# A change to a kernel

A Trainium2 kernel in raw Bass. Each change is traced through the code before it is run; then its result is given, and at the end why.

## The inputs

From the reference program:

~~~python
D_MODEL = 1024
BATCH = 1
SEQ = 256
DEPTH = 2
GRID_W = 64
CTX_LEN = 256
N_MIXERS = 2
HEAD_DIM = 64
DA_HEADS = D_MODEL // (2 * HEAD_DIM)
NA_HEADS = D_MODEL // HEAD_DIM
NA_WIN_ROWS = 8
NA_WIN_COLS = 16
D_FF = ((8 * D_MODEL + 3 * 256 - 1) // (3 * 256)) * 256
ROPE_THETA = 10000.0
Q_BLOCK = 128
EPS = 1e-6
DEPTH_2 = 1
D_CONV = D_MODEL
CONV_WIDTH = 3
MLA_HEADS = 8
QK_NOPE = 128
QK_ROPE = 64
V_HEAD = 128
Q_LORA = 256
KV_LORA = 128
MEM_LEN = 256
MEM_HEADS = 4
MEM_HEAD_DIM = D_MODEL // MEM_HEADS
N_EXPERTS = 16
EXPERT_FF = 1024
CAPACITY_FACTOR = 2
IN_COLS = 3 * D_CONV + Q_LORA + KV_LORA + QK_ROPE + 2 * D_MODEL
_drawn_inputs = setup_inputs
def setup_inputs(seed=0):
    out = dict(first_inputs(seed))
    for name, value in second_inputs(seed + 1).items():
        if name != "x":
            out[name + "_2"] = value
    return out
def setup_inputs(seed=0):
    import zlib
    import numpy as np
    out = dict(_drawn_inputs(seed))
    spreads = {}
    factors = {'norm_mix': 2.88,
     'da_lambda_q1': 4.303,
     'da_lambda_k1': 8.0,
     'da_subln': 3.575,
     'na_rpb': 8.0,
     'norm_mix_g_2': 2.962,
     'conv_b_2': 5.307,
     'q_norm_g_2': 8.0,
     'kv_norm_g_2': 8.0,
     'b_gate_2': 5.979,
     'norm_mem_g_2': 8.0,
     'norm_memkv_g_2': 8.0,
     'norm_moe_g_2': 3.894,
     'norm_final_g_2': 2.828}
    for name, (base, spread) in spreads.items():
        noise = np.random.default_rng([zlib.crc32(name.encode()), seed]).standard_normal(out[name].shape)
        drawn = base * np.exp(spread * noise) if base else spread * noise
        out[name] = __import__('jax').numpy.asarray(drawn.astype(out[name].dtype))
    for name, factor in factors.items():
        out[name] = (out[name] * factor).astype(out[name].dtype)
    return out
~~~

## The kernel

This version passes the check below. Parts that the changes do not touch are left out, as marked.

~~~python
from contextlib import ExitStack
import itertools
import numpy as np
import concourse.bass as bass
from concourse import mybir
F32 = mybir.dt.float32
I32 = mybir.dt.int32
U32 = mybir.dt.uint32
ALU = mybir.AluOpType
ACT = mybir.ActivationFunctionType
AX = mybir.AxisListType
P = 128
D = 1024
KC = D // P
# ... lines 15 to 28 left out
NE = 16
CAP = 2 * LAT // NE
SLOTS = 8
EXPERT_SLOTS = 6
AHEAD = 1
BEHIND = 4
UNIT = KC * P
# ... lines 36 to 39 left out
DOUBLE = 2 * UNIT
FOURFOLD = 4 * UNIT
# ... lines 42 to 82 left out
def plan():
    stages = [
# ... lines 85 to 106 left out
        Stage("experts", None, 0, 0, "D"),
# ... lines 108 to 111 left out
        s.u0, s.c0, s.a0, s.d0, s.k0 = unit, chunk, a, d, k
# ... lines 113 to 130 left out
        self.eng, self.sem, self.n = eng, sem, 0
    def link(self, ins):
        self.n += 1
        ins.then_inc(self.sem, 1)
        self.eng.wait_ge(self.sem, self.n)
def diffusion_moe_kernel(nc, t, out):
    st = plan()
    ctx = ExitStack()
    with ctx:
        def sb(name, shape, dt=F32):
            return ctx.enter_context(nc.sbuf_tensor(name, shape, dt))
        def sem(name):
            return ctx.enter_context(nc.semaphore(name))
# ... lines 144 to 168 left out
        ps = ctx.enter_context(nc.psum_tensor("ps", [P, 8, 512], F32))
# ... lines 170 to 179 left out
        lat = slice(CTX, TOK)
# ... lines 181 to 280 left out
        for j in range(6):
            over = [i for i in range(SLOTS) if (memo0 + i) % SLOTS * WIDE < (j + 1) * DOUBLE
                    and (memo0 + i) % SLOTS * WIDE + UNIT > j * DOUBLE]
            ring_needs.append((memo0 + max(over) + 1, j))
        ring_needs.sort()
        expert_ring = [aux[:, 3072:7168]] + [ring_all[:, j * FOURFOLD:(j + 1) * FOURFOLD] for j in range(3)]\
            + [xn[:, :, :].rearrange("p k t -> p (k t)"), halves[:, :, :, :].rearrange("p a k t -> p (a k t)")]
        assert len(expert_ring) == EXPERT_SLOTS
        experts = {n: t[n].rearrange("(u a) p d -> u (a p d)", a=4).rearrange("u (p x) -> u p x", p=P)
                   for n in ("gate", "up", "down")}
        turned_banks = ((4, 5), (0, 6))
        hs = aux[:, 0:2048].rearrange("p (s d) -> p s d", s=2)
        sel = aux[:, 2048:3072].rearrange("p (s n) -> p s n", s=2)
        first_gate = work[:, 0:DOUBLE]
# ... lines 295 to 297 left out
        affT = work[0:NE, 4640:4896]
        top = work[0:NE, 4896:4928]
# ... lines 300 to 306 left out
        xe = aux[:, 11264:11776].rearrange("p (k n) -> p k n", k=KC)
# ... lines 308 to 316 left out
        unread = work[:, 0:DOUBLE]
# ... lines 318 to 326 left out
        s_eland = [sem(f"expert_unit_landed_{i}") for i in range(EXPERT_SLOTS)]
# ... lines 328 to 330 left out
        s_used = sem("unit_used")
# ... lines 332 to 393 left out
        s_gl = sem("last_product_of_group")
        s_zh = sem("second_columns_of_mixed_rows")
        s_zt = sem("mixed_rows_turned")
        s_zsb = sem("mixed_rows_turned_in_sbuf")
        s_moe = sem("moe_pe")
        s_seed = sem("tokens_in_output_sums")
        s_moeD = sem("moe_vector")
        s_moeA = sem("moe_scalar")
        s_sg = sem("expert_silu")
        s_he = sem("expert_hidden")
        s_xe = sem("expert_tokens")
        s_gx = sem("expert_gates_staged")
        s_tokd = sem("token_diagonals")
        s_tokr = sem("token_row_in_psum")
        s_psel = sem("choices_of_next_pair")
        s_gath = sem("tokens_of_next_pair")
        s_pair = sem("choice_of_pair")
        s_hturn = sem("expert_hidden_turned")
        s_hT = sem("expert_hidden_turned_in_sbuf")
        s_ye = sem("expert_out_in_sbuf")
        s_scat = sem("expert_out_scattered")
        s_ssq = sem("output_squares")
        s_res = sem("later_output_rows")
# ... lines 417 to 422 stand in the diff
        s_outr = sem("output_rstd")
        s_wout = sem("weighted_output_rows")
        s_out = sem("output_stored")
        c_dve = sem("vector_steps")
        norms = [
            ("nmem", memT, memG, KC, LAT, "memkv", 0, None),
            ("n0", hT, xn[:, :, :], KC, TOK, "mix0", 0, 0),
            ("suba", xn[:, 0:4, :], xn[:, 0:4, :], 4, TOK, "subln", 2, None),
            ("subb", xn[:, 4:8, :], xn[:, 4:8, :], 4, TOK, "subln", 2, None),
            ("n1c", halves[:, 0], xn[:, :, 0:CTX], KC, CTX, "ffn0", 0, 1),
            ("n1l", h2, xn[:, :, lat], KC, LAT, "ffn0", 0, 1),
            ("n2c", halves[:, 0], xn[:, :, 0:CTX], KC, CTX, "mix1", 0, 2),
            ("n2l", h2, xn[:, :, lat], KC, LAT, "mix1", 0, 2),
            ("n3", h2, x2, KC, LAT, "ffn1", 0, 3),
            ("nfm", h2, x2, KC, TOK, "final", 0, None),
            ("nq", u[:, 24:26, :], u[:, 24:26, :], 2, LAT, "qn", 1, None),
            ("nkv", u[:, 26:27, :], u[:, 26:27, :], 1, LAT, "kvn", 2, None),
            ("nq2", h2, x2, KC, LAT, "mem", 0, None),
            ("nmoe", h2, xn[:, :, lat], KC, LAT, "moe", 0, None),
        ]
        NORM, nd, na, nsq = {}, 0, 0, [0, 0]
        for n, (name, src, dst, nk, T, g, inv, m) in enumerate(norms):
            NORM[name] = dict(n=n, src=src, dst=dst, nk=nk, T=T, g=g, inv=inv, m=m, n0=nd, a0=na)
# ... lines 446 to 537 left out
        def _(sp):
            sp.dma_start(cols[:, :], t["cols"]).then_inc(s_mem, 16)
            sp.dma_start(memT, t["memT"]).then_inc(s_mem, 16)
            def stream(src, u0, off, n, width):
                full = n // SLOTS if n > 3 * SLOTS and u0 >= SLOTS else 0
                def load(i, j):
                    s = (u0 + j) % SLOTS
                    if u0 + j >= SLOTS or not isinstance(i, int):
                        sp.wait_ge(s_used, i * SLOTS + (u0 + j - SLOTS + 1))
                    sp.dma_start(ring[:, s, 0:width], src[i * SLOTS + (off + j)]).then_inc(s_land[s], 16)
                if full:
                    with sp.Fori(0, full) as i:
# ... lines 550 to 553 left out
            def early_units(a, b):
                for j in range(a, b):
                    sp.dma_start(early[j], experts["down"][2 * (j % 2) + j // 2]).then_inc(s_early, 16)
            for s in st.values():
                if s.name == "memo":
                    sp.wait_ge(s_used, st["mix"].u0 + 8)
                    early_units(0, 3)
                if s.name == "memk":
                    stream(t["memkv"], 0, 0, 1, UNIT)
                    sp.dma_start(cond[:, :, :], t["cond"]).then_inc(s_small, 16)
                    sp.dma_start(cst[:, :], t["consts"]).then_inc(s_small, 16)
                    stream(t["memkv"], 1, 1, 4, UNIT)
                    sp.dma_start(halves[:, 0], t["ctxT"]).then_inc(s_x, 16)
                    sp.dma_start(h2, t["xT"]).then_inc(s_x, 16)
# ... lines 568 to 570 left out
            sp.wait_ge(s_osb, JOBS["mem"][3])
            early_units(3, EARLY)
            def second_gate_block(b):
                a = DOUBLE + 512 * b
                sp.dma_start(second_gate[b], experts["gate"][0][:, a:a + 512]).then_inc(s_gate1, 16)
            for b in range(3):
                second_gate_block(b)
            u0 = st["experts"].u0
            def half_of_first(n, h):
                part, j = divmod(n + AHEAD, 4)
                j = (0, 2, 3, 1)[j] if part == 0 else j
                cut = slice(DOUBLE * h, DOUBLE * h + DOUBLE)
                sp.dma_start(expert_ring[n][:, cut], experts[("gate", "up")[part]][2 * (j % 2) + j // 2][:, cut])\
# ... lines 584 to 587 left out
            for need, j in ring_needs:
                sp.wait_ge(s_used, need)
                half_of_first(1 + j // 2, j % 2)
            sp.wait_ge(s_part, NORM["nmoe"]["n"] + 1)
            sp.dma_start(first_gate, experts["gate"][0][:, 0:DOUBLE]).then_inc(s_gate0, 16)
            sp.wait_ge(s_moe, 1)
            second_gate_block(3)
            sp.wait_ge(s_moe, 4)
            half_of_first(4, 0)
            half_of_first(4, 1)
            sp.wait_ge(s_seed, 1)
            half_of_first(5, 1)
            def last_units(i, base, pair):
                rows = "p (a d) -> p a d"
                for h in range(2):
                    cut = slice(DOUBLE * h, DOUBLE * h + DOUBLE)
                    for e in range(2):
                        n = base + 8 + e
                        if h == 0:
                            sp.wait_ge(s_used, i * 12 + (u0 + n - EXPERT_SLOTS + 1))
                        sp.dma_start(expert_ring[n % EXPERT_SLOTS][:, cut],
                                     experts["down"][i * 4 + 4 * pair + 2 * e][:, cut])\
                          .then_inc(s_second if h else s_eland[n % EXPERT_SLOTS], 16)
                for e in range(2):
                    n = base + 10 + e
                    sp.wait_ge(s_used, i * 12 + (u0 + n - EXPERT_SLOTS + 1))
                    sp.dma_start(expert_ring[n % EXPERT_SLOTS][:, 0:DOUBLE],
                                 experts["down"][i * 4 + 4 * pair + 2 * e + 1][:, 0:DOUBLE]).then_inc(s_third, 16)
                for h in range(2):
                    for e in range(2):
                        n = base + 10 + e
                        half = slice(512 * h, 512 * h + 512)
                        sp.dma_start(expert_ring[n % EXPERT_SLOTS].rearrange(rows, a=4)[:, 2:4, half],
                                     experts["down"][i * 4 + 4 * pair + 2 * e + 1].rearrange(rows, a=4)[:, 2:4, half])\
                          .then_inc(s_llast if h else s_eland[n % EXPERT_SLOTS], 16)
            def pair_units(i, base, pair, parts, last=False):
                for part, name in enumerate(parts):
                    for j in range(4):
                        n = 4 * part + j
                        if base + n < EXPERT_SLOTS and base < 0 or last and n >= 8:
                            continue
                        slot = (base + n) % EXPERT_SLOTS
# ... lines 630 to 636 stand in the diff
            last_units(NE // 2 - 2, 8 - AHEAD, 1)
            for h in range(2):
                for q in range(2):
                    sp.wait_ge((s_resA, s_res)[q], h + 1)
                    sp.dma_start(out[q][:, 512 * h:512 * h + 512],
                                 otok[:, q, 512 * h:512 * h + 512]).then_inc(s_out, 16)
            sp.wait_ge(s_out, 64)
        @block.gpsimd
        def _(pool):
            pool.dma_start(lamv[:, :, :].rearrange("p a b -> p (a b)"),
                           bass.AP(t["lam"].tensor, 0, [[0, P], [1, 4 * HD]])).then_inc(s_lamin, 16)
            pool.wait_ge(s_scond, 1)
            pool.dma_start(wr[:, :, 0:NE], t["wr"]).then_inc(s_bias, 16)
            pool.wait_ge(s_mem, 32)
            for n in range(MOD_UNITS):
                (l, g), part, k = MOD_GROUPS[n // 16], n // 8 % 2, n % 8
                if n >= 3:
                    pool.wait_ge(s_mused, 2 * (n - 2))
                if n == MOD_EARLY:
                    pool.wait_ge(s_osb, JOBS["da"][3])
                pool.dma_start(mod_unit(n), t[f"ada{l}"][16 * g + 2 * k + part]).then_inc(s_mland[n % 3], 16)
            pool.wait_ge(s_mred, len(MOD_GROUPS))
            pool.wait_ge(s_used, st["down0h"].u0)
            table = HEADS * RPB_R * RPB_C
# ... lines 661 to 682 left out
        def _(pe):
# ... lines 684 to 692 left out
            def bank_free(s, i, c, per=0):
# ... lines 694 to 697 left out
                elif s.owner == "AD":
                    base, sm = (s.a0, s_freeA) if c % 2 == 0 else (s.d0, s_freeD)
                    pe.wait_ge(sm, i * (per // 2) + (base + c // 2 - 2 + 1))
# ... lines 701 to 704 left out
            def bank(s, c):
                return (s.c0 + c) % 4
            def computed(s, c, mm):
                if s.raises(c)[0] == "used":
                    mm.then_inc(s_used, s.share[1])
                else:
                    mm.then_inc(s_chunk, 1)
            def rows(s, rhs, T, nk=KC, per_chunk=1, ready=None, between=None, straight=False):
# ... lines 713 to 716 left out
                def unit(i, j):
# ... lines 718 to 721 left out
                    for k in range(kper):
                        kk = part * kper + k
                        if ready and j < per_chunk:
                            pe.wait_ge(ready[0], ready[1] + kk)
                        mm = pe.matmul(ps[:, bank(s, c), 0:T], ring[:, slot(s.u0, j), k * P:(k + 1) * P], rhs(kk),
                                       start=kk == 0, stop=kk == nk - 1)
                    mm.then_inc(s_used, 1)
# ... lines 729 to 738 left out
            def seven(s, ready=None, between=None, lead=True):
# ... lines 740 to 745 left out
                def parts(m):
                    b = pair_bank(s, m)
                    gate, up = ring[:, slot(s.u0, 2 * m), 0:UNIT], ring[:, slot(s.u0, 2 * m + 1), 0:UNIT]
                    return gate, up, ps[:, b, 0:LAT], ps[:, b + 1, 0:LAT], ps[:, b + 1, LAT:TOK], ps[:, b + 2, 0:LAT], \
                        ps[:, b + 2, LAT:TOK]
                def first(m):
                    gate, up, p1, p6, p7, p4, p5 = parts(m)
# ... lines 753 to 759 left out
                    for k in range(4):
                        if m == 0 and ready:
                            pe.wait_ge(ready[0], ready[1] + k)
                        mm = pe.matmul(p1, gate[:, k * P:(k + 1) * P], xn[:, k, 0:CTX], start=k == 0, stop=False,
                                       skip_group_check=True)
                    mm.then_inc(s_p1, 1)
                def second(m):
                    gate, up, p1, p6, p7, p4, p5 = parts(m)
                    pe.wait_ge(s_p1sb, order(s, m) + 1)
                    for k in range(4, KC):
                        if m == 0 and ready:
                            pe.wait_ge(ready[0], ready[1] + k)
                        mm = pe.matmul(p1, gate[:, k * P:(k + 1) * P], xn[:, k, 0:CTX], start=False, stop=k == KC - 1,
                                       skip_group_check=True)
                    mm.then_inc(s_p2, 1)
                def others(m):
                    gate, up, p1, p6, p7, p4, p5 = parts(m)
# ... lines 777 to 786 left out
                    product(m, p7, up[:, 0:512], lambda k: T3[:, k, :]).then_inc(s_pq, 1)
                    if m >= 2 + s.plain:
                        pe.wait_ge(*later_done(s, m - 2))
                    product(m, p4, up[:, 512:UNIT], lambda k: T4[:, k, :])
# ... lines 791 to 794 left out
                def last(m):
                    gate, up, p1, p6, p7, p4, p5 = parts(m)
# ... lines 797 to 801 left out
                    mm.then_inc(s_used, 2)
# ... lines 803 to 812 left out
                if s.plain:
                    early, late = slice(0, CTX), lat
# ... lines 815 to 821 left out
                    plain(1, 1, late).then_inc(s_used, 2)
# ... lines 823 to 836 left out
            def seven_narrow(s, tokens, ready, clear, between=None):
                T1, T2, T3, T4 = token_sums[s.name]
                early, later = slice(0, P), slice(P, LAT)
# ... lines 840 to 845 left out
                def parts(m):
                    b = pair_bank(s, m)
                    gate, up = ring[:, slot(s.u0, 2 * m), 0:UNIT], ring[:, slot(s.u0, 2 * m + 1), 0:UNIT]
                    return gate, up, ps[:, b, 0:P], ps[:, b + 1, 0:P], ps[:, b + 1, P:LAT], ps[:, b + 2, 0:P], \
                        ps[:, b + 2, P:LAT]
                def first(m):
                    gate, up, p1, p6, p7, p4, p5 = parts(m)
# ... lines 853 to 857 left out
                    for k in range(4):
                        if m == 0:
                            pe.wait_ge(ready[0], ready[1] + k)
                        mm = pe.matmul(p1, gate[:, k * P:(k + 1) * P], tokens[:, k, early], start=k == 0, stop=False,
                                       skip_group_check=True)
                    mm.then_inc(s_p1, 1)
                def second(m):
                    gate, up, p1, p6, p7, p4, p5 = parts(m)
                    pe.wait_ge(s_p1sb, order(s, m) + 1)
                    for k in range(4, KC):
                        if m == 0:
                            pe.wait_ge(ready[0], ready[1] + k)
                        mm = pe.matmul(p1, gate[:, k * P:(k + 1) * P], tokens[:, k, early], start=False,
                                       stop=k == KC - 1, skip_group_check=True)
                    mm.then_inc(s_p2, 1)
                def others(m):
                    gate, up, p1, p6, p7, p4, p5 = parts(m)
# ... lines 875 to 883 left out
                    product(p7, up[:, 0:512], lambda k: T3[:, k // 2, k % 2, :]).then_inc(s_pq, 1)
                    if m >= 2:
                        pe.wait_ge(*later_done(s, m - 2))
                    product(p4, up[:, 512:UNIT], lambda k: T4[:, k // 2, k % 2, :])
                    product(p5, S1, lambda k: T1[:, k // 2, k % 2, :], first=False, last=False).then_inc(s_pq, 1)
                def last(m):
                    gate, up, p1, p6, p7, p4, p5 = parts(m)
                    S4 = weight_sums[s.name][m % 2][2]
                    pe.wait_ge(s_up, order(s, m) + 1)
                    product(p5, S4, lambda k: tokens[:, 4 + k, later], first=False).then_inc(s_used, 2)
# ... lines 894 to 906 left out
            def seven_down(s, between):
                def tokens_of(half, sl):
                    return lambda k: hid[:, 11 * half + k, sl]
                early, late = slice(0, CTX), lat
# ... lines 911 to 938 left out
                def others(m):
# ... lines 940 to 947 left out
                    product(ps[:, b + 2, LAT:TOK], sums("S4"), tokens_of(1, late), first=False).then_inc(s_used, 4)
# ... lines 949 to 965 left out
            def narrow_down(s, before):
                T1, T2, T3, T4 = token_sums[s.name]
                early, later = slice(0, P), slice(P, LAT)
# ... lines 969 to 993 left out
                def others(m):
# ... lines 995 to 1001 left out
                    product(ps[:, b + 1, 0:P], sums(S2), sums(T2)).then_inc(s_used, 1)
# ... lines 1003 to 1008 left out
                    product(ps[:, b + 2, 0:P], unit(m, 3), sums(T4)).then_inc(s_used, 3)
# ... lines 1010 to 1052 left out
            def tokens(s, lhs, order, after=None, inside=None):
                seen = -1
                for c, (g, q) in enumerate(order):
# ... lines 1056 to 1061 left out
                    for k in range(KC):
                        if inside and (c, k) in inside:
                            inside[c, k]()
                        mm = pe.matmul(ps[:, bank(s, c), 0:512], lhs(k, q),
# ... lines 1066 to 1109 left out
            def first_heads(s):
                def part(c, ks):
                    for k in ks:
# ... lines 1113 to 1115 left out
                        mm = pe.matmul(ps[:, bank(s, c), :], ring[:, slot(s.u0, c), k * P:(k + 1) * P], xn[:, k, :],
# ... lines 1117 to 1131 left out
                for c in range(4):
                    part(c, range(4, KC)).then_inc(s_used, 1)
            def halved(s, rhs, nk, between):
                n = s.halves
                parts = s.units // n
                for j in range(2 * n):
                    c = j % n
                    bank_free(s, 0, j)
                    for part in range(parts):
                        landed(s.u0, 0, c * parts + part)
                        for k in range(nk // parts):
                            kk = part * (nk // parts) + k
                            mm = pe.matmul(ps[:, bank(s, j), 0:LAT], ring[:, slot(s.u0, c * parts + part), k * P:(k + 1) * P],
                                           rhs(kk, j // n), start=kk == 0, stop=kk == nk - 1)
                        if j >= n:
                            mm.then_inc(s_used, 1)
# ... lines 1148 to 1241 left out
            halved(st["wo0h"], lambda k, later: xn[:, k, lat if later else slice(0, CTX)], KC,
# ... lines 1243 to 1245 left out
            halved(st["down0h"], lambda k, later: hid[:, k, lat if later else slice(0, CTX)], FC,
# ... lines 1247 to 1267 left out
            def groups_of_columns(first, last, between=None):
# ... lines 1269 to 1317 left out
                def last_product_of(G):
# ... lines 1319 to 1321 left out
                    for k in range(4):
                        mm = pe.matmul(p5, x(4 + k, 1), S4[:, k], start=False, stop=k == 3, skip_group_check=True)
                        if k == 0:
                            mm.then_inc(s_used, 2)
                        elif k == 2:
                            mm.then_inc(s_used, 2)
# ... lines 1328 to 1361 left out
            for name, mper, nk, rhs in small_rows:
                s = st[name]
                for c in range(s.chunks):
# ... lines 1365 to 1368 left out
                    for k in range(nk):
                        n = (c % mper) * nk + k
                        mm = pe.matmul(ps[:, bank(s, c), 0:LAT], ring[:, slot(s.u0, j), n * P:(n + 1) * P], rhs(k),
# ... lines 1372 to 1377 left out
            for c in range(4):
                bank_free(s, 0, c)
                computed(s, c, pe.matmul(ps[:, bank(s, c), 0:512], u[:, 26, (c // 2) * P:(c // 2 + 1) * P],
# ... lines 1381 to 1385 left out
            pe.transpose(ps[:, 6, 0:P], ident, ident).then_inc(s_used, 1)
# ... lines 1387 to 1430 left out
            mm.then_inc(s_moe, 1)
            def turn_tokens(q):
                for k in range(KC):
                    mm = pe.transpose(ps[:, turned_banks[q][k // 4], (k % 4) * P:(k % 4 + 1) * P],
                                      N["dst"][:, k, q * P:(q + 1) * P], ident)
                mm.then_inc(s_moe, 1)
            def seed(q, j):
                for k in range(4 * j, 4 * j + 4):
                    mm = pe.matmul(ps[:, 2 * q + j, (k % 4) * P:(k % 4 + 1) * P], h2[:, k, q * P:(q + 1) * P],
                                   ident, start=k % 4 == 0, stop=False, skip_group_check=True)
                return mm
            turn_tokens(1)
            pe.wait_ge(s_moeD, 1)
            for q in range(2):
                mm = pe.transpose(ps[0:NE, 7, q * P:(q + 1) * P], aff[:, q, :], ident)
            mm.then_inc(s_moe, 1)
            turn_tokens(0)
            seed(1, 0)
            seed(1, 1)
            seed(0, 1)
            pe.wait_ge(s_moeA, 1)
            seed(0, 0).then_inc(s_seed, 1)
            pe.wait_ge(s_moeA, 2)
            for _ in range(3):
# ... lines 1455 to 1468 stand in the diff
                which = own.rearrange("p (g e n) -> p e n g", e=2, n=CAP)
                for e in range(2):
                    for a in range(2):
                        mm = pe.matmul(ps[64 * e:64 * e + 64, 7, 8 * a:8 * a + 8],
                                       turned_top[:, a, :, :].rearrange("p h n -> p (h n)"), which[:, e, 0, :], start=True,
                                       stop=True)
                mm.then_inc(s_moe, 1)
            u0 = st["experts"].u0
            def hidden(k, e):
                return hTe[:, k % 4, 64 * e + 32 * (k // 4):64 * e + 32 * (k // 4) + 32]
            def constants():
                for _ in range(2):
                    pe.matmul(ps[:, 6, :], ident, cst[:, 0:512], start=True, stop=True)
            def blocks(unit):
                return [unit[:, 512 * b:512 * b + 512] for b in range(unit.shape[-1] // 512)]
            PER_PART, PER_PAIR, FIRST_GATE = 4, 12, (1, 0)
# ... lines 1485 to 1490 stand in the diff
                        if ahead:
                            srcs.append(blocks(early[2 * kk + e]))
                        elif n < 0:
                            pe.wait_ge(s_gate0, 16)
                            pe.wait_ge(s_gate1, 64)
                            srcs.append(blocks(first_gate) + second_gate)
                        elif n < EXPERT_SLOTS and base < 0:
# ... lines 1498 to 1503 stand in the diff
                    for a in range(4):
                        k = 4 * kk + a
                        for e in range(2):
                            for h in range(2):
                                o = 64 * e + 32 * h
# ... lines 1509 to 1514 stand in the diff
            def gathered_tokens(k, e):
# ... lines 1516 to 1522 stand in the diff
                    pe.wait_ge(s_moeD, 5)
                product(i, base, 1, gathered_tokens)
                pe.wait_ge(s_he, i + (pair + 1))
                for c in range(4):
                    mm = pe.transpose(ps[:, 6, c * P:(c + 1) * P], hp[:, c * P:(c + 1) * P], ident)
                mm.then_inc(s_hturn, 1)
                pe.wait_ge(s_hT, i + (pair + 1))
                if not last:
                    pe.wait_ge(s_psel, i + (pair + 1))
                    gathered(pair_sel).then_inc(s_gath, 1)
                if pair == 0:
                    pe.wait_ge(s_xe, 2)
                    product(0, base + PER_PAIR - PER_PART, 0, gathered_tokens)
                    pe.wait_ge(s_early, 16 * EARLY)
                if last:
                    return
                mm = product(i, base, 2, hidden, ahead=pair == 0)
                if pair == 0:
                    mm.then_inc(s_moe, 1)
                pe.wait_ge(s_ye, i + (pair + 1))
                pe.wait_ge(s_gx, i + (pair + 1))
                for q in range(2):
                    for h in range(2):
# ... lines 1546 to 1548 left out
            pair_steps(0, 0, -AHEAD)
            pair_steps(0, 1, 8 - AHEAD, gated=True)
            with pe.Fori(0, NE // 2 - 3) as i:
                pair_steps(i, 2, 20 - AHEAD)
            pair_steps(NE // 2 - 2, 1, 8 - AHEAD, last=True)
            def last_product(kk, h):
                for a in range(2):
                    for e in range(2):
                        o, n, r = 64 * e + 32 * a, 16 - AHEAD + kk // 2 * 2 + e, kk % 2 * 2 + a
                        mm = pe.matmul(ps[o:o + 32, (7, 5)[h], :], hidden(2 * kk + a, e),
                                       expert_ring[n % EXPERT_SLOTS][:, r * UNIT + h * 512:r * UNIT + (h + 1) * 512],
                                       start=kk == 0, stop=kk == 3)
# ... lines 1561 to 1564 left out
            for kk in range(4):
                if kk in (1, 2):
                    constants()
                if kk in (1, 2):
                    pe.wait_ge((s_second, s_third)[kk - 1], 32)
                for e in range(2 if kk in (0, 3) else 0):
                    n = 16 - AHEAD + kk // 2 * 2 + e
                    pe.wait_ge(s_eland[n % EXPERT_SLOTS], (NE // 2 - 2) * (12 // EXPERT_SLOTS * 16)
                               + 16 * (n // EXPERT_SLOTS))
                mm = last_product(kk, 0)
                if kk < 3:
                    last_product(kk, 1)
# ... lines 1577 to 1586 left out
        def chunk_ready(eng, s, i, c, per=0):
            which, n = s.raises(c)
            eng.wait_ge(s_used if which == "used" else s_chunk, i * (per * s.units // s.chunks) + n)
# ... lines 1590 to 1602 left out
        def _(act):
# ... lines 1604 to 1622 left out
            def group_sums(name, dst=stats):
                N = NORM[name]
                act.wait_ge(s_part, N["n"] + 1)
                if name in head_half:
                    act.activation(stats2[:, head_half[name], :], ps[:, 5, :], ACT.Copy).then_inc(s_acopy, 1)
                else:
                    g = 32 * min(N["nk"], 4)
                    act.activation(dst[0:g, 0:N["T"]], ps[0:g, norm_banks.get(name, 5), 0:N["T"]],
                                   ACT.Copy).then_inc(s_acopy, 1)
            def mod_rows(n):
                act.wait_ge(s_mred, n + 1)
                act.activation(stats, ps[:, 6 if n else 4, :], ACT.Copy).then_inc(s_mrows, 1)
            def shift(name, ks=range(KC)):
                N = NORM[name]
                l, part = MODS[N["m"]]
                for k in ks:
# ... lines 1639 to 1647 left out
            def copy_out(s, dst, scale=1.0, func=ACT.Copy, bias_col=None, only=None):
# ... lines 1649 to 1656 left out
            def first_half(s, m, scale=1.0):
                act.wait_ge(s_p1, order(s, m) + 1)
                act.activation(second_sum[:, m % 2, :], ps[:, pair_bank(s, m), 0:LAT], ACT.Copy,
                               scale=scale).then_inc(s_p1sb, 1)
            def pair_copies(s, c0, beside=None, lead=True):
                for m in range(-2 if lead else 0, s.chunks // 2):
# ... lines 1663 to 1667 left out
                    if m >= 0:
                        act.wait_ge(s_p2, order(s, m) + 1)
                        act.activation(qk[:, c0 + 2 * m, 0:CTX], ps[:, pair_bank(s, m), 0:LAT], ACT.Copy,
# ... lines 1671 to 1673 left out
            def pair_silus(s, beside):
                first_half(s, 1)
                shift("n1l")
                act.wait_ge(s_used, s.u0 + 2)
# ... lines 1678 to 1690 left out
            def silu_moved(s, m):
# ... lines 1692 to 1694 left out
                gate = moved[m % 2]
                act.activation(silu_out[:, m % 2, 0:LAT], gate[:, 0:LAT], ACT.Silu,
                               bias=gate[:, LAT:LAT + 1]).then_inc(s_silu, 1)
            def narrow_half(s, m):
                act.wait_ge(s_p1, order(s, m) + 1)
                act.activation(narrow_parts(s, m)[0], ps[:, pair_bank(s, m), 0:P], ACT.Copy).then_inc(s_p1sb, 1)
# ... lines 1701 to 1725 left out
            def pair_out(j):
                J = jobs[j]
                act.wait_ge(s_pv, groups_before(j + 1))
                act.activation(J["evac"], ps[:, 2 + J["o"] % 2, 0:LAT], ACT.Copy).then_inc(s_osb, 1)
            def head_squares(o):
                squares(("suba", "subb")[o // 4], o % 4)
            def turned(j):
                J = jobs[j]
                for g, blocks in enumerate(J["groups"]):
                    G, w = J["g0"] + g, len(blocks) * P
                    act.wait_ge(s_pt, G + 1)
                    if "pair" in J:
                        act.wait_ge(s_pv, J["g0"] - 2 * J["tile"] - 4)
                        act.activation(pair_block(J["pair"], J["tile"], g),
                                       ps[:, G % 2, :].rearrange("p (e n) -> p e n", e=2), ACT.Copy).then_inc(s_ptsb, 1)
# ... lines 1741 to 1743 left out
                    act.activation(PT[:, G % 4, 0:w], ps[:, G % 2, 0:w], ACT.Copy).then_inc(s_ptsb, 1)
# ... lines 1745 to 1851 left out
            def first_of_group(G):
# ... lines 1853 to 1855 left out
                act.activation(second_sum[:, G % 2, :], ps[:, 3 * (G % 2), 0:LAT], ACT.Copy).then_inc(s_g1sb, 1)
            def gates(G):
                act.wait_ge(s_freeD, group_end(G))
                for q in range(2):
                    cut = gate_rows[:, q, 512 * G:512 * G + 512]
                    act.activation(cut, cut, ACT.Sigmoid).then_inc(s_gate, 1)
# ... lines 1862 to 1866 left out
            for m in range(s.chunks // 2):
# ... lines 1868 to 1871 left out
                act.activation(u[:, PLAIN_IN + 2 * m, 0:P], ps[:, pair_bank(s, m), 0:P], ACT.Copy).then_inc(s_freeA, 1)
# ... lines 1873 to 1887 left out
            for g in range(2):
                for later in (1, 0):
                    act.wait_ge(s_zt, 2 * g + 2 - later)
                    c = 8 + 4 * g + 2 * later
                    ins = act.activation(u[:, c:c + 2, :], ps[:, 6 + later, :].rearrange("p (c t) -> p c t", c=2),
                                         ACT.Copy)
                ins.then_inc(s_zsb, 4)
            squares("nq2")
            group_sums("nq2")
            attention("mem")
            squares("nmoe")
            group_sums("nmoe")
            act.wait_ge(s_rmax, 1)
            for q in range(2):
                ins = act.activation(aff[:, q, :], ps[:, 7, NE * q:NE * (q + 1)], ACT.Exp, scale=rs[:, q:q + 1],
                                     bias=small[:, 120 + q:121 + q], accum_out=small[:, 122 + q:123 + q])
            ins.then_inc(s_rexp, 1)
            for q in (1, 0):
                act.wait_ge(s_moe, 2 if q else 4)
                for j, b in enumerate(turned_banks[q]):
                    ins = act.activation(hs[:, q, 512 * j:512 * j + 512].rearrange("p (a n) -> p n a", a=4),
                                         ps[:, b, :].rearrange("p (n a) -> p n a", a=4),
                                         ACT.Copy, scale=rs[:, q:q + 1])
# ... lines 1911 to 1918 stand in the diff
                act.activation(sg, ps[:, 4, :], ACT.Silu).then_inc(s_sg, 1)
                act.wait_ge(s_hturn, i + (pair + 1))
                act.activation(hTe, ps[:, 6, :].rearrange("p (c n) -> p c n", c=4), ACT.Copy).then_inc(s_hT, 1)
                if last:
                    return
                if isinstance(i, int):
                    act.wait_ge(s_moe, 8)
                else:
                    act.wait_ge(s_used, i * 12 + (base + 12))
                act.activation(ye, ps[:, 7, :], ACT.Copy).then_inc(s_ye, 1)
            pair_steps(0, 0, u0 - AHEAD)
            with act.Fori(0, NE // 2 - 2) as i:
                pair_steps(i, 1, u0 + 8 - AHEAD)
            pair_steps(NE // 2 - 2, 1, u0 + 8 - AHEAD, last=True)
            def last_squares(h, q):
                act.wait_ge(s_lscat, 2 * h + q + 1)
                act.activation(unread[:, 512 * (2 * h + q):512 * (2 * h + q) + 512], ps[:, 2 * q + h, :], ACT.Square,
                               accum_out=small[:, 112 + 2 * h + q:113 + 2 * h + q]).then_inc(s_ssq, 1)
            act.wait_ge(s_lprod, 1)
            act.activation(ye, ps[:, 7, :], ACT.Copy).then_inc(s_ye, 1)
            last_squares(0, 0)
            act.wait_ge(s_lprod, 2)
            act.activation(ye_last, ps[:, 5, :], ACT.Copy).then_inc(s_ye, 1)
# ... lines 1942 to 1946 left out
            for h in range(2):
                act.activation(otok[:, 0, 512 * h:512 * h + 512], otok[:, 0, 512 * h:512 * h + 512], ACT.Copy,
                               scale=rs[:, 0:1]).then_inc(s_resA, 1)
        @block.vector
        def _(dve):
# ... lines 1952 to 1974 left out
            def rstd(name, n, r=rs):
# ... lines 1976 to 1978 left out
                if name in head_half:
                    of = slice(16 * head_half[name], 16 * head_half[name] + 16)
# ... lines 1981 to 2005 left out
            def scale(name, bc, ks=None):
                N = NORM[name]
                for k in ks or range(N["nk"]):
# ... lines 2009 to 2011 left out
                    elif N["T"] == TOK:
                        for c, sl in enumerate((slice(0, CTX), lat)):
# ... lines 2014 to 2088 left out
            def sum_tokens(s, shifted):
# ... lines 2090 to 2096 left out
                if s.plain:
                    dve.wait_ge(s_used, s.u0 + 2)
                dve.tensor_tensor(T3, b22, b12, ALU.subtract).then_inc(s_tsum, 1)
            def sum_weights(s, m, beside=None):
# ... lines 2101 to 2105 left out
                gate, up = units
                if m >= 2:
                    dve.wait_ge(s_used, s.u0 + 2 * (m - 1))
                link(dve.tensor_tensor(S1, up[:, 0:512], up[:, 512:UNIT], ALU.add))
                link(dve.tensor_tensor(S2, S1, gate[:, 0:512], ALU.subtract))
                if beside:
                    beside()
                dve.tensor_tensor(up[:, 0:512], gate[:, 0:512], up[:, 0:512], ALU.subtract)
                dve.tensor_tensor(S4, gate[:, 512:UNIT], S2, ALU.subtract).then_inc(s_wsum, 1)
# ... lines 2115 to 2128 left out
            def pair_sums(s, c0, n, mods):
                for m in range(s.chunks // 2):
                    scale = pair_scale(s, m)
                    plus, p, half = pair_halves(s, m, scale if scale < 1 else None)
                    up = qk[:, c0 + 2 * m + 1, :].rearrange("p (a t) -> p a t", a=2)
                    plus(up, p.rearrange("p (a t) -> p a t", a=2),
# ... lines 2135 to 2137 left out
                    dve.wait_ge(s_used, s.u0 + 2 * (m + 1))
# ... lines 2139 to 2141 left out
            def pair_products(s, beside):
# ... lines 2143 to 2145 left out
                for m in range(1, FC):
                    mods = 0 if m in (4, 13) else 1
                    plus, p, half = pair_halves(s, m)
                    up = hid[:, m, :].rearrange("p (a t) -> p a t", a=2)
                    plus(up, p.rearrange("p (a t) -> p a t", a=2),
# ... lines 2151 to 2155 left out
                    dve.wait_ge(s_used, s.u0 + 2 * (m + 1))
# ... lines 2157 to 2162 left out
            def down_products(s):
                b11, b12, b21, b22 = (hid[:, 11 * i:11 * i + 11, sl] for i in (0, 1) for sl in (slice(0, CTX), lat))
                T1, T2, T3, T4 = (down_sums[n][0][1]
                              for n in ("T1", "T2", "T3", "T4"))
                def weights(m):
# ... lines 2168 to 2172 left out
                    def parts(name, left, right, op):
                        for k0, v in down_sums[name]:
                            k = slice(k0, k0 + v.shape[1])
# ... lines 2176 to 2189 left out
                dve.wait_ge(s_used, s.u0)
# ... lines 2191 to 2197 left out
                for m in range(3):
# ... lines 2199 to 2214 left out
                    dve.wait_ge(s_used, s.u0 + 4 * (m + 1))
# ... lines 2216 to 2242 left out
            def narrow_down_sums(s, before):
                b11, b12, b21, b22 = (hid[:, 11 * i:11 * i + 11, sl] for i in (0, 1)
                                      for sl in (slice(0, P), slice(P, LAT)))
# ... lines 2246 to 2260 left out
                for m in range(s.chunks // 2):
# ... lines 2262 to 2273 left out
                    link(gated(2 * m + 1, slice(0, LAT), summed))
                    dve.wait_ge(s_p2, order(s, m) + 1)
                    gated(2 * m, slice(0, P), ps[:, b, 0:P])
# ... lines 2277 to 2280 left out
                    gated(2 * m, slice(P, LAT), half).then_inc(s_freeD, 2)
# ... lines 2282 to 2294 left out
            def moved_product(s, m):
                up = moved[2 + m % 2]
                dve.wait_ge(s_silu, m + 1)
                dve.wait_ge(s_freeD, s.d0 + 2 * m + 2)
                dve.scalar_tensor_tensor(hid[:, m, 0:LAT], up[:, 0:LAT], up[:, LAT:LAT + 1], silu_out[:, m % 2, 0:LAT],
# ... lines 2300 to 2310 left out
            def narrow_halves(s, m, up, later=None, beside=None):
# ... lines 2312 to 2317 left out
                dve.tensor_tensor(up.rearrange("p (a t) -> p a t", a=2),
# ... lines 2319 to 2322 left out
                dve.wait_ge(s_used, s.u0 + 2 * (m + 1))
# ... lines 2324 to 2548 left out
            def group_rows(G, following=False):
                name, g = groups[G]
                b, half = 3 * (G % 2), second_sum[:, G % 2, :]
                first, second = slice(512 * g, 512 * g + 256), slice(512 * g + 256, 512 * g + 512)
                def place(q, at, src):
# ... lines 2554 to 2557 left out
                    gate = gate_rows[:, q, D + at.start:D + at.stop]
                    link(dve.tensor_tensor(mixed_rows[:, q, at], src, gate, ALU.mult))
# ... lines 2560 to 2624 left out
            for tap, o, i in ((0, slice(1, LAT), slice(0, LAT - 1)), (2, slice(0, LAT - 1), slice(1, LAT))):
# ... lines 2626 to 2652 left out
            attention("mem")
            for q in range(2):
                ins = dve.tensor_scalar(gx[:, 0, q * P:(q + 1) * P], ident, const("token")[:, q:q + 1], None, ALU.mult)
            ins.then_inc(s_tokd, 1)
            for c in range(KC):
                add(st["memo"], c)
                if c == 4:
                    dve.wait_ge(s_tokr, 1)
                    link(dve.tensor_copy(token_row, ps[:, 7, 0:LAT]))
                dve.wait_ge(s_freeD, st["memo"].d0 + c + 1)
                weighted("nmoe", c)
            rstd("nmoe", 2)
            dve.wait_ge(s_moe, 1)
            link(dve.tensor_reduce(small[:, 118:120], ps[:, 7, 0:2 * NE].rearrange("p (q e) -> p q e", q=2), AX.X,
                                   ALU.max))
            dve.scalar_tensor_tensor(small[:, 120:122], small[:, 118:120], -1.0, rs[:, 0:2], ALU.mult,
                                     ALU.mult).then_inc(s_rmax, 1)
            dve.wait_ge(s_rexp, 1)
            link(dve.reciprocal(small[:, 126:128], small[:, 122:124]))
            dve.tensor_tensor(aff, aff, small[:, 126:128].unsqueeze(2).to_broadcast([P, 2, NE]),
                              ALU.mult).then_inc(s_moeD, 1)
            dve.wait_ge(s_moe, 3)
            link(dve.tensor_copy(affT, ps[0:NE, 7, 0:LAT]))
            for r in range(CAP // 8):
# ... lines 2677 to 2683 stand in the diff
            def spread_out(a, b):
                return dve.tensor_tensor(spread[:, a * CAP:b * CAP].rearrange("p (e n) -> p e n", e=b - a),
                                         blocks[:, a:b, :], topf.unsqueeze(1).to_broadcast([NE, b - a, CAP]), ALU.mult)
            def choose(cut):
                for q in range(2):
                    ins = dve.tensor_scalar(sel[:, q, cut], ps[:, 5, cut], const("token")[:, q:q + 1], None,
                                            ALU.is_equal)
                return ins
            spread_out(0, 2).then_inc(s_moeD, 1)
            for a, v in enumerate((topf, top)):
                ins = dve.tensor_copy(turned_top[:, a, :, :], v.unsqueeze(1).to_broadcast([NE, 2, CAP]))
            ins.then_inc(s_moeD, 1)
            dve.wait_ge(s_moe, 5)
            choose(slice(0, 2 * CAP)).then_inc(s_sel, 1)
            spread_out(2, NE).then_inc(s_moeD, 1)
            dve.wait_ge(s_moe, 7)
            choose(slice(2 * CAP, 512)).then_inc(s_moeD, 1)
            dve.tensor_copy(choice[:, :, 0], ps[:, 7, 0:8])
            for h in range(2):
                ins = dve.tensor_scalar(choice[:, :, 1 + h], ps[:, 7, 8:16], const("halves")[:, h:h + 1], None,
                                        ALU.mult)
            link(ins)
            dve.wait_ge(s_moeD, 5)
            u0 = st["experts"].u0
            def pair_steps(i, pair, base, last=False):
                dve.wait_ge(s_sg, i + (pair + 1))
                dve.wait_ge(s_used, i * 12 + (base + 8))
# ... lines 2711 to 2713 left out
                if not last:
                    dve.tensor_copy(pair_sel, sel[:, :, bass.ds(i * (2 * CAP) + (pair + 1) * 2 * CAP, 2 * CAP)])\
# ... lines 2716 to 2722 left out
                if not last:
                    dve.wait_ge(s_gath, i + (pair + 1))
                    dve.tensor_copy(xe, ps[:, 6, :].rearrange("p (k n) -> p k n", k=KC)).then_inc(s_xe, 1)
                    dve.wait_ge(s_scat, i + (pair + 1))
            pair_steps(0, 0, u0 - AHEAD)
            with dve.Fori(0, NE // 2 - 2) as i:
                pair_steps(i, 1, u0 + 8 - AHEAD)
            pair_steps(NE // 2 - 2, 1, u0 + 8 - AHEAD, last=True)
# ... lines 2731 to 2733 left out
            def weighted_out(h, q):
                dve.wait_ge(s_ssq, 2 * h + q + 1)
                cut = slice(512 * h, 512 * h + 512)
                dve.tensor_tensor(otok[:, q, cut], ps[:, 2 * q + h, :], grow[:, cut], ALU.mult).then_inc(s_wout, 1)
# ... lines 2738 to 2771 left out
def _constants():
# ... lines 2773 to 2788 left out
    put("halves", (np.arange(P)[:, None] // CAP % 2 == np.arange(2)[None, :]).astype(np.float32))
# ... lines 2790 to 2799 left out
def kernel(**inputs):
# ... lines 2801 to 2803 left out
    arrays = {
# ... lines 2805 to 2808 left out
        "own": (np.arange(NE)[:, None] == (np.arange(NE * CAP) // CAP)[None, :]).astype(np.float32),
# ... lines 2810 to 2842 left out
    for n, src in (("gate", "w_exp_gate_2"), ("up", "w_exp_up_2"), ("down", "w_exp_down_2")):
# ... lines 2844 to 2852 left out
~~~

## The check

Each version is built for the chip and then run in the instruction-level simulator with its race detector on. The run must end, and the outputs must be finite and agree with the reference within bounds. A version can fail by a data race, a semaphore race, a deadlock, NaN or inf, wrong values, a read of memory that it has not written, or a refusal by the build. The simulator fills memory that was never written with NaN and refuses most reads of bytes that still belong to an earlier tile. The race detector takes semaphore waits and drains, with what follows from them, as order. Queue order serves between TensorE's matmuls and transposes, except in the row-tile case below; on another engine it does not order a compute instruction's write after an earlier compute instruction's read, whatever the distance. It also counts as data races, when nothing orders them, two engines on one PSUM bank and 32-partition quadrant, reads included; two matmuls from different row tiles of one tiling mode into one bank and quadrant; and two Pool instructions in which different Q7 cores both read or both write the same 16 partitions, the cores being counted from each operand's start partition. A wait on an engine's compute instruction covers its earlier compute instructions. Most reads of SBUF or PSUM bytes last written under another tensor's name are refused, padding included.

## Change 1, to the kernel above

~~~diff
--- before.py
+++ after.py
@@ -417,6 +417,10 @@
         s_resA = sem("first_output_rows")
         s_second = sem("second_rows_of_last_units_landed")
         s_third = sem("third_rows_of_last_units_landed")
+        s_rows = sem("first_rows_of_ring_units_read")
+        s_rland = sem("first_rows_of_reused_units_landed")
+        s_half = sem("half_of_first_tokens_gathered")
+        s_xhalf = sem("half_of_first_tokens_copied")
         s_llast = sem("second_halves_of_last_units_landed")
         s_lprod = sem("halves_of_last_product")
         s_lscat = sem("blocks_of_last_pair_scattered")
@@ -630,7 +634,10 @@
                         sp.wait_ge(s_used, i * 12 + (u0 + base + n - EXPERT_SLOTS + 1))
                         sp.dma_start(expert_ring[slot], experts[name][i * 4 + (4 * pair + 2 * (j % 2) + j // 2)])\
                           .then_inc(s_eland[slot], 16)
-            pair_units(0, -AHEAD, 0, ("gate", "up"))
+            for h in range(2):
+                cut = slice(DOUBLE * h, DOUBLE * h + DOUBLE)
+                sp.wait_ge(*((s_used, u0 + 1) if h else (s_rows, 1)))
+                sp.dma_start(expert_ring[0][:, cut], experts["up"][3][:, cut]).then_inc(s_eland[0] if h else s_rland, 16)
             with sp.Fori(0, NE // 2 - 2) as i:
                 pair_units(i, 8 - AHEAD, 1, ("gate", "up", "down"))
             pair_units(NE // 2 - 2, 8 - AHEAD, 1, ("gate", "up", "down"), last=True)
@@ -1455,14 +1462,15 @@
                 pe.matmul(ps[:, 6, :], ident, cst[:, 0:512], start=True, stop=True)
             pe.wait_ge(s_moeD, 2)
             pe.matmul(ps[:, 5, 0:2 * CAP], ones[0:NE, :], spread[:, 0:2 * CAP], start=True, stop=True).then_inc(s_moe, 1)
-            def gathered(choices):
-                for k in range(KC):
+            def gathered(choices, ks=range(KC)):
+                for k in ks:
                     for q in range(2):
                         mm = pe.matmul(ps[:, 6, k * 2 * CAP:(k + 1) * 2 * CAP], hs[:, q, k * P:(k + 1) * P], choices[:, q, :],
                                        start=q == 0, stop=q == 1)
                 return mm
             pe.wait_ge(s_sel, 1)
-            gathered(sel[:, :, 0:2 * CAP]).then_inc(s_moe, 1)
+            gathered(sel[:, :, 0:2 * CAP], range(4, KC)).then_inc(s_half, 1)
+            gathered(sel[:, :, 0:2 * CAP], range(4)).then_inc(s_moe, 1)
             def other_choices():
                 pe.wait_ge(s_moeD, 4)
                 pe.matmul(ps[:, 5, 2 * CAP:512], ones[0:NE, :], spread[:, 2 * CAP:512], start=True, stop=True)
@@ -1485,6 +1493,8 @@
             def product(i, base, part, lhs, ahead=False, order=None):
                 first, order = order == FIRST_GATE, order or (0, 1)
                 for kk in order:
+                    if first:
+                        pe.wait_ge(*((s_xe, 1), (s_xhalf, 1))[kk])
                     srcs = []
                     for e in range(2):
                         n = 3 * e - 1 if first and kk == 0 else e if first else base + 4 * part + 2 * kk + e
@@ -1498,6 +1508,8 @@
                             pe.wait_ge(s_efirst[n], 32)
                             srcs.append(blocks(expert_ring[n]))
                         else:
+                            if base < 0:
+                                pe.wait_ge(s_rland, 16)
                             pe.wait_ge(s_eland[n % EXPERT_SLOTS], i * (12 // EXPERT_SLOTS * 16)
                                        + 16 * (n // EXPERT_SLOTS))
                             srcs.append(blocks(expert_ring[n % EXPERT_SLOTS]))
@@ -1509,6 +1521,8 @@
                                 mm = pe.matmul(ps[o:o + 32, (4, 5, 7)[part], :], lhs(k, e),
                                                srcs[e][2 * a + h], start=kk == order[0] and a == 0,
                                                stop=kk == order[-1] and a == 3)
+                            if a == 1 and first and kk == 1 and e == 0:
+                                mm.then_inc(s_rows, 1)
                             if a == 3 and not ahead and not (first and kk == e == 0):
                                 mm.then_inc(s_used, 1)
                 return mm
@@ -1516,7 +1530,8 @@
                 return xe[:, k, e * CAP:(e + 1) * CAP]
             def pair_steps(i, pair, base, last=False, gated=False):
                 if not gated:
-                    pe.wait_ge(s_xe, i + (pair + 1))
+                    if pair:
+                        pe.wait_ge(s_xe, i + (pair + 1))
                     product(i, base, 0, gathered_tokens, order=FIRST_GATE if pair == 0 else None)
                 if pair == 0:
                     other_choices()
@@ -1911,8 +1926,11 @@
                     if q and j == 0:
                         ins.then_inc(s_moeA, 1)
             ins.then_inc(s_moeA, 1)
+            act.wait_ge(s_half, 1)
+            act.activation(xe[:, 4:KC], ps[:, 6, 8 * CAP:16 * CAP].rearrange("p (k n) -> p k n", k=4),
+                           ACT.Copy).then_inc(s_xhalf, 1)
             act.wait_ge(s_moe, 6)
-            act.activation(xe, ps[:, 6, :].rearrange("p (k n) -> p k n", k=KC), ACT.Copy).then_inc(s_xe, 1)
+            act.activation(xe[:, 0:4], ps[:, 6, 0:8 * CAP].rearrange("p (k n) -> p k n", k=4), ACT.Copy).then_inc(s_xe, 1)
             u0 = st["experts"].u0
             def pair_steps(i, pair, base, last=False):
                 act.wait_ge(s_used, i * 12 + (base + 4))
@@ -2677,7 +2695,8 @@
                 a = slice(8 * r, 8 * r + 8)
                 link(dve.max(top[:, a], affT))
                 link(dve.max_index(topi[:, a], top[:, a], affT))
-                link(dve.match_replace(affT, top[:, a], affT, -1.0))
+                if r < CAP // 8 - 1:
+                    link(dve.match_replace(affT, top[:, a], affT, -1.0))
             link(dve.tensor_copy(topf, topi))
             dve.wait_ge(s_tab, 32)
             blocks = own.rearrange("p (e n) -> p e n", e=NE)
~~~

### Trace

1. Hunks in order.
 - Four new semaphores: `s_rows`, `s_rland`, `s_half`, `s_xhalf`.
 - SP: `pair_units(0, -AHEAD, 0, ("gate", "up"))` becomes two half loads into `expert_ring[0]` from `experts["up"][3]`, on `s_rland` and `s_eland[0]`.
 - PE: `gathered` takes `ks`. The first gather is split into k 4..7 (`s_half`) and k 0..3 (`s_moe`), both into PSUM bank 6.
 - PE `product`: waits on `s_xhalf` or `s_xe` per kk in the first gate product, a wait on `s_rland`, and an increment of `s_rows`.
 - PE `pair_steps`: the `s_xe` wait stays only for pair != 0.
 - ACT: the copy of bank 6 to `xe` is split in two, on `s_half` and `s_moe` 6.
 - DVE: the last `match_replace` on `affT` is skipped.

2. Sizes. CAP = 2 * 256 // 16 = 32 (LAT is 256, since `affT` of 256 columns fits it). One k block is 2 * CAP = 64 columns. k = 4 starts at 256 and k = 7 ends at 512. k = 0..3 fill 0..255. Bank 6 of `ps` ([P, 8, 512] F32) is 2 KiB per partition, so both halves sit in one bank. The ACT operands `8 * CAP:16 * CAP` = 256:512 and `0:8 * CAP` = 0:256 match; each rearranges to 4 x 64, and `xe` is [P, 8, 64]. The shapes agree, and an fp32 read of PSUM by ScalarE into SBUF is legal.

3. SP replacement. In the old call, base = -1 and items with base + n < 6 are skipped, leaving n = 7: slot (6) % 6 = 0, part 1 ("up"), j = 3, index 2 * 1 + 1 = 3, wait `s_used` >= u0 - 1 + 7 - 6 + 1 = u0 + 1. The new code loads the same unit: `cut` is 0:2048, then 2048:4096, with UNIT = 1024. The second half keeps the u0 + 1 wait and the `s_eland[0]` increment of 16. The total on `s_eland[0]` is unchanged, so later thresholds hold.

4. Does the first half overwrite something unread? It waits on `s_rows` >= 1. In the first gate product, `order` is (1, 0). At kk = 1 the unit index is `n = e`, so e = 0 reads `expert_ring[0]`. Blocks are `2 * a + h`: a = 0 reads blocks 0 and 1, a = 1 reads blocks 2 and 3, which is columns 0..2047. The increment sits at `a == 1 and first and kk == 1 and e == 0`, after the h loop, on the h = 1 matmul of block 3. All four reads precede it in TensorE order, and the Trainium skill's tensor engine page says matmuls complete in program order. That write is ordered. For the second half, the e = 0, a = 3 matmul raises `s_used` to u0 + 1, as the first release of the stage; it follows the reads of blocks 4..7.

5. Is the reload waited for before it is used? Slot 0's second fill is n = 6: part 1, base + 4 + 2 * 1 + 1 = -1 + 7 = 6, at kk = 1, e = 1. The branch is the `else`, with `base < 0`, so it waits `s_rland` 16 and `s_eland[0]` 0 + 16 * 1 = 16. Each semaphore carries one DMA for that threshold, so a full 16 means landed. Could the `base < 0` line be hit elsewhere too early? Part 2 of pair 0 runs with `ahead=True` and uses `early`, while the later gate product has base -1 + 12 - 4 = 7, not negative. No cycle arises: `s_rows` depends on `s_xhalf`, `s_half` and earlier landings only.

6. `xe` readers. `((s_xe, 1), (s_xhalf, 1))[kk]` gives `s_xhalf` at kk = 1, which reads k = 4..7, and `s_xe` at kk = 0, which reads k = 0..3. These are exactly the halves the two ACT instructions write. `if pair:` drops only a wait that these replace; by the part 1 product, both have been waited on. `s_xe` still reaches 1 by ACT and 2 by DVE later, so `pe.wait_ge(s_xe, 2)` counts as before.

7. `s_moe` count: the gather still raises it once, on the last matmul of its second part. The act wait of 6 therefore still means all eight k blocks are complete. No other wait moves.

8. DVE hunk. For CAP // 8 = 4 rounds, r = 3 now omits `match_replace`. Its output `affT` serves only the next round's `max`, and the following printed line is `link(dve.tensor_copy(topf, topi))`, which reads `topi`, already linked. `top` is also read later and linked. No value changes.

9. Bank 6 between the two gathers. The PE lines are
 `gathered(sel[:, :, 0:2 * CAP], range(4, KC)).then_inc(s_half, 1)`
 `gathered(sel[:, :, 0:2 * CAP], range(4)).then_inc(s_moe, 1)`.
 No wait stands between them. When k = 7, q = 1 completes, `s_half` becomes 1 and PE is free to run eight more matmuls, k = 0..3 by q = 0..1, writing `ps[:, 6, 0:256]` on all 128 partitions.
 ACT has `act.wait_ge(s_half, 1)` and then reads `ps[:, 6, 8 * CAP:16 * CAP]`, bank 6, columns 256..511, all four quadrants. Does anything put this read before or after the second gather? The only wait before the read is `s_half`, which covers the first gather. `act.wait_ge(s_moe, 6)` comes after the read. PE first waits on `s_xhalf` inside `product`, after the second gather has been issued. Thus neither side waits for the other.

10. Do disjoint columns save it? The Trainium skill's PSUM page says that a TensorE write and a ScalarE read of the same bank and quadrant collide even at disjoint columns, and that guarding must be by bank and quadrant rather than address. The stated check counts exactly that as a data race. Both accesses span partitions 0..127, so no quadrant is separate.

11. Could the PE accumulation flags also go wrong? Each k block starts with q = 0 `start` and finishes with q = 1 before the next block, so cleared bits of other columns harm no open group. The values would be right if timing were harmless.

12. Remaining neighbours. The second ACT copy waits for `s_moe` 6, after which PE goes on to the product in bank 4, then `other_choices` in bank 5 and 7. Later bank 6 writes, the transposes after `s_he`, come well after both `xe` waits. Those are ordered.

13. Weighing. The ring reload, the semaphore counts and the skipped `match_replace` hold. The one fault is the unordered pair on bank 6: the PE write of columns 0..255 against the ACT read of columns 256..511. It exists on every schedule because no semaphore links them, and no deadlock or uninitialised read precedes it. Forecast: the race detector reports a PSUM bank conflict.

Verdict before the run: it fails with a data race (chance of passing: 4 in 100).

### Result

The version failed with a data race.

~~~text
PsumBankConflict: PSUM bank conflict (core 0): Activation READ(ps) and the earlier PE WRITE(ps) both use PSUM bank 6, partitions 0-31, and nothing orders them: the earlier instruction is PE instruction #4342 and engine Activation is only synchronized with PE instructions through #4334.
Prior Instruction I-6767 :  PE Matmult out=[dt.float32@ps_set+3264:[[4096, 128], [1, 64]]] in=[dt.float32@aux_set+2560:[[12288, 128], [1, 64]], dt.float32@aux_set+1408:[[12288, 128], [1, 128]]] start_tensor_calc=False stop_tensor_calc=True tile_size=(128, 128) tile_position=(0, 0)  update:S[moe_pe]++1
Current Instruction I-8733 : ACT Activation wait:S[half_of_first_tokens_gathered]>=1 out=[dt.float32@aux_set+11520:[[12288, 128], [1, 256]]] in=[dt.float32@ps_set+3328:[[4096, 128], [1, 256]], 0, 1, 0] func=ActivationFunctionType.Copy  update:S[half_of_first_tokens_copied]++1
~~~

## Trying a fix

Steps 9 and 10 of the trace found this fault. The message's PE write at `ps_set+3264` is k = 3, q = 1 of the second gather, #4342, eight matmuls past #4334, which `s_half` covers; its ACT read at `ps_set+3328` is bank 6, columns 256..511. The two gathers need separate banks.

~~~diff
--- before.py
+++ after.py
@@ -1463,12 +1463,12 @@
             pe.wait_ge(s_moeD, 2)
             pe.matmul(ps[:, 5, 0:2 * CAP], ones[0:NE, :], spread[:, 0:2 * CAP], start=True, stop=True).then_inc(s_moe, 1)
-            def gathered(choices, ks=range(KC)):
+            def gathered(choices, ks=range(KC), b=6):
                 for k in ks:
                     for q in range(2):
-                        mm = pe.matmul(ps[:, 6, k * 2 * CAP:(k + 1) * 2 * CAP], hs[:, q, k * P:(k + 1) * P], choices[:, q, :],
+                        mm = pe.matmul(ps[:, b, k * 2 * CAP:(k + 1) * 2 * CAP], hs[:, q, k * P:(k + 1) * P], choices[:, q, :],
                                        start=q == 0, stop=q == 1)
                 return mm
             pe.wait_ge(s_sel, 1)
-            gathered(sel[:, :, 0:2 * CAP], range(4, KC)).then_inc(s_half, 1)
+            gathered(sel[:, :, 0:2 * CAP], range(4, KC), 4).then_inc(s_half, 1)
             gathered(sel[:, :, 0:2 * CAP], range(4)).then_inc(s_moe, 1)
             def other_choices():
@@ -1928,5 +1928,5 @@
             ins.then_inc(s_moeA, 1)
             act.wait_ge(s_half, 1)
-            act.activation(xe[:, 4:KC], ps[:, 6, 8 * CAP:16 * CAP].rearrange("p (k n) -> p k n", k=4),
+            act.activation(xe[:, 4:KC], ps[:, 4, 8 * CAP:16 * CAP].rearrange("p (k n) -> p k n", k=4),
                            ACT.Copy).then_inc(s_xhalf, 1)
             act.wait_ge(s_moe, 6)
~~~

The first gather moves to bank 4, whose turned tokens ACT has copied out by `s_moeA` 2. The second gather fills bank 6 while ACT reads bank 4. The gate product overwrites bank 4 only after PE's `s_xhalf` wait, and `s_xe` still guards bank 6. No count or allocation changes. The remaining risk is a fault hidden behind this one, in the split ring reload or in a left-out reader of `affT`; both look sound in the printed lines. Chance of passing: 88 in 100.

The patched version passed the check.

The run confirms that separate banks cure the fault: the early copy and the second gather may still overlap, and the patch adds no wait. It does not test the ring reload or the dropped `match_replace` alone, and the patched version was not run on a chip. "The two gathers need separate banks" is too strong: a wait on `s_xhalf` before the second gather would also order the pair, at the cost of that overlap.

## Why change 1 failed

The rule is that of the check and of the Trainium skill's PSUM page: TensorE writes and ScalarE reads are kept apart by bank and 32-partition quadrant, whatever the columns. Before the change, a single copy waited for `s_moe` 6, after the whole gather.

Results on a chip could be wrong: the page measured such a pair raising `PSUM_COLLISION`, with wrong data for colliding readers. This version was not run on a chip.

The trace in hindsight. Steps 9 and 10 decided it, with the right pair of accesses and the right rule. Step 9 calls `s_half` the only wait before the read; ACT's waits on `s_moe` 2 and 4 stand before it too, but neither covers the second gather.

Step 8 is false in "serves only the next round's `max`": the next round's `max_index` and `match_replace` read `affT` as well. The end holds as far as the code is printed, since no printed line reads `affT` after the last round.

The ring reload, the `s_rland` counts and the dropped `match_replace` stand unchanged in the patched version, which passed, so together they hold in the simulator. Step 12 rests on printed lines: the product, `other_choices` and the transposes after `s_he` all stand in the code or the diff.

To carry over. When a copy out of PSUM is started early by splitting the matmuls that fill one bank, check that no later matmul writes any column of that bank and quadrant before the copy has finished; disjoint columns give no protection.
